# A change to a kernel

A Trainium2 kernel in raw Bass. Each change is traced through the code before it is run; then its result is given, and at the end why.

## The inputs

From the reference program:

~~~python
D_MODEL = 1024
BATCH = 1
SEQ = 256
DEPTH = 2
DEC_BATCH = 8
DEC_SEQ = 8
PAST_LEN = 2048
PAGE_SIZE = 128
BRANCH_W = D_MODEL
N_BRANCH = 3
D_FF = ((8 * D_MODEL // 3 + 127) // 128) * 128
CHUNK = 128
EPS = 1e-6
RET_HEADS = 8
RET_DK = BRANCH_W // RET_HEADS
RET_DV = BRANCH_W // RET_HEADS
RET_GN_EPS = 1e-5
ROPE_BASE = 10000.0
SSM_HEADDIM = 64
SSM_HEADS = BRANCH_W // SSM_HEADDIM
SSM_GROUPS = 2
SSM_STATE = 128
CONV_W = 4
CONV_DIM = BRANCH_W + 2 * SSM_GROUPS * SSM_STATE
RWKV_HEADDIM = 64
RWKV_HEADS = BRANCH_W // RWKV_HEADDIM
LORA_W = 64
LORA_A = 64
LORA_G = 128
RWKV_PROJ = 3 * BRANCH_W + LORA_W + LORA_A + LORA_G
RWKV_GN_EPS = 64e-5
N_MEM = 256
X_HEADS = 4
X_HEAD_DIM = D_MODEL // X_HEADS
RET_PROJ = 4 * BRANCH_W
SSM_PROJ = BRANCH_W + CONV_DIM + SSM_HEADS
GATE_PROJ = N_BRANCH * D_MODEL
PROJ = RET_PROJ + SSM_PROJ + RWKV_PROJ + GATE_PROJ
PROJ_SPLITS = [RET_PROJ, RET_PROJ + SSM_PROJ, RET_PROJ + SSM_PROJ + RWKV_PROJ]
~~~

The reference program's inputs, by name, type and shape:

~~~text
x_prompt: float32 [1, 256, 1024]
x_sample: float32 [8, 8, 1024]
mem_prompt: float32 [1, 256, 1024]
state_ret: float32 [2, 8, 8, 128, 128]
state_ssm: float32 [2, 8, 16, 64, 128]
state_conv: float32 [2, 8, 3, 1536]
state_rwkv: float32 [2, 8, 16, 64, 64]
state_shift: float32 [2, 8, 1, 3328]
cache_mem_k: float32 [2, 8, 256, 4, 256]
cache_mem_v: float32 [2, 8, 256, 4, 256]
ffa_norm: float32 [2, 1024]
ffa_w1: float32 [2, 1024, 2816]
ffa_w3: float32 [2, 1024, 2816]
ffa_w2: float32 [2, 2816, 1024]
mix_norm: float32 [2, 1024]
w_in: float32 [2, 1024, 13072]
ssm_conv_w: float32 [2, 4, 1536]
ssm_conv_b: float32 [2, 1536]
ssm_dt_bias: float32 [2, 16]
ssm_a_log: float32 [2, 16]
ssm_d: float32 [2, 16]
ssm_norm: float32 [2, 1024]
rwkv_mu: float32 [2, 3328]
rwkv_w0: float32 [2, 1024]
rwkv_w_w2: float32 [2, 64, 1024]
rwkv_a0: float32 [2, 1024]
rwkv_w_a2: float32 [2, 64, 1024]
rwkv_w_g2: float32 [2, 128, 1024]
rwkv_k_k: float32 [2, 1024]
rwkv_k_a: float32 [2, 1024]
rwkv_r_k: float32 [2, 16, 64]
rwkv_lnx_g: float32 [2, 1024]
rwkv_lnx_b: float32 [2, 1024]
w_branch: float32 [2, 3, 1024, 1024]
w_out: float32 [2, 1024, 1024]
xattn_norm: float32 [2, 1024]
mem_norm: float32 [2, 1024]
xattn_wq: float32 [2, 1024, 1024]
xattn_wk: float32 [2, 1024, 1024]
xattn_wv: float32 [2, 1024, 1024]
xattn_wo: float32 [2, 1024, 1024]
ffb_norm: float32 [2, 1024]
ffb_w1: float32 [2, 1024, 2816]
ffb_w3: float32 [2, 1024, 2816]
ffb_w2: float32 [2, 2816, 1024]
final_norm: float32 [1024]
~~~

## The kernel

This version passes the check below. Parts that the changes do not touch are left out, as marked.

~~~python
from contextlib import ExitStack, nullcontext
import math
import numpy as np
import concourse.bass as bass
from concourse import mybir
from concourse.alu_op_type import AluOpType as ALU
F32, F32R = mybir.dt.float32, mybir.dt.float32r
ACT = mybir.ActivationFunctionType
AX_X = mybir.AxisListType.X
P = 128
D = 1024
KT = D // P
L = 2
TP = 256
NS, SL = 8, 8
# ... lines 16 to 22 left out
NX = 4
CB = 12
RT = 26
C64 = 64
NCH = TP // C64
LEVELS = 5
# ... lines 29 to 32 left out
PF = {}
# ... lines 34 to 51 left out
AHEAD = 2
# ... lines 53 to 60 left out
RANK = {_p: _i for _i, _p in enumerate(SPLIT)}
# ... lines 62 to 67 left out
def constants():
# ... lines 69 to 74 left out
    pos = np.concatenate([np.arange(TP), np.tile(PAST + np.arange(SL), NS)]).astype(np.float32)
    fr = np.float32(10000.0) ** (-np.arange(64, dtype=np.float32) / np.float32(64))
    ang = (pos[None, :] * fr[:, None].astype(np.float32)).astype(np.float32)
    c["cos"] = np.tile(np.cos(ang), (2, 1))
    c["sin"] = np.concatenate([np.sin(ang), -np.sin(ang)])
    c["eps"] = np.tile([[EPS, RET_EPS, RWKV_EPS, 10 * np.log(2)]], (P, 1))
# ... lines 81 to 95 stand in the diff
    c["seqcol"] = two(np.arange(64)[:, None] // SL == np.arange(NS)[None, :])
    seqrow = (np.arange(NS)[:, None] == np.arange(64)[None, :] // SL)
# ... lines 98 to 104 stand in the diff
    c["reset64"] = np.tile(r, (P, 1))
    r = np.ones(T)
    r[:TP:P] = 0
    r[TP::SL] = 0
# ... lines 109 to 133 left out
class Marks:
    def __init__(self, sem, names):
        self.sem = sem
        self.value = {n: i + 1 for i, n in enumerate(names)}
        self.hits = 0
        assert len(self.value) == len(names)
    def hit(self, name):
        self.hits += 1
        assert self.value[name] == self.hits, (name, self.value[name], self.hits)
        return self.hits
class Engine:
    def __init__(self, eng, own):
        self.eng, self.own, self.n = eng, own, 0
    def __call__(self, ins):
        self.n += 1
        ins.then_inc(self.own, 1)
        self.eng.wait_ge(self.own, self.n)
    def mark(self, ins, marks, name):
        value = marks.hit(name)
        ins.then_inc(marks.sem, 1)
        self.eng.wait_ge(marks.sem, value)
    def wait(self, marks, name):
        self.eng.wait_ge(marks.sem, marks.value[name])
    def restart(self):
        self.eng.sem_clear(self.own)
        self.n = 0
NORMS = ["ffa", "mix", "mem", "xattn", "ffb"]
SUMS = ["mix", "mem", "xattn", "ffb"]
PAIRS = {"ffa": "ffa13", "mix": "rwkv", "ret": "ret_out", "ssd": "ssd_out", "rwkv": "rwkv_out", "out": "out",
         "mem": "memk", "xattn": "xq", "xo": "xo", "ffb": "ffb13"}
PARTS = range(4)
# ... lines 165 to 170 stand in the diff
def two_ahead(first, then, n):
    return [(first, 0), (first, 1)] + [s for b in range(n) for s in ((then, b), (first, b + 2)) if s[1] < n]
def levels_of(c):
    return list(range(1, (SLEVELS if c == NCH else LEVELS) + 1))
def rwkv_steps(engine):
    out = []
    for c in range(NCH + 1):
# ... lines 178 to 202 stand in the diff
    if engine == "P":
        out += [("update", p) for p in range(KT)]
    return out
def ssd_steps(engine):
    out = {"P": ["tok"], "V": ["x", "u", "dt", "small", "tok", (0, "cumd")], "A": ["e", "ln", "exps", "negated"]}[engine]
# ... lines 208 to 228 left out
def ret_steps(engine):
# ... lines 230 to 233 left out
    steps = [(tb, q) for tb in range(3) for q in range(2)]
# ... lines 235 to 243 left out
UNITS = [("p", t, hd) for t in range(2) for hd in range(NX)] + [("s", b, 0) for b in SAMPLES]
def att_steps(engine):
    n, four = len(UNITS), 2 * NX + 3
# ... lines 247 to 263 left out
def build(nc, ins, outs):
    with ExitStack() as ctx:
# ... lines 266 to 277 left out
        omu = ctx.enter_context(nc.sbuf_tensor("omu", [P, RT], F32))
# ... lines 279 to 281 left out
        pendt = ctx.enter_context(nc.sbuf_tensor("chunk_decay", [P, KT * (NCH + NS)], F32))
        gp = ctx.enter_context(nc.psum_tensor("gemm_banks", [P, RING, 512], F32))
        mp = ctx.enter_context(nc.psum_tensor("mixer_banks", [P, 4, 512], F32))
        def bank(k):
            return mp[:, k, :] if k < 4 else gp[:, k - 4, :]
# ... lines 287 to 291 left out
        class Region:
            def __init__(self, at=0, end=AW):
                self.at, self.end = at, end
            def __call__(self, *dims):
                n = math.prod(dims)
                assert self.at + n <= self.end, (self.at, n, self.end)
                v = arena[:, self.at:self.at + n]
                self.at += n
                return split(v, *dims)
        def split(v, *dims):
            if len(dims) < 2:
                return v
            names = "abcdef"[:len(dims)]
            return v.rearrange(f"p ({' '.join(names)}) -> p {' '.join(names)}", **dict(zip(names, dims)))
        def K(name, lo=0, hi=P):
            a, n = CONST[name]
            return const[lo:hi, a:a + n]
        def PR(name, i=0, parts=P):
            a, _ = PF[name]
# ... lines 311 to 313 left out
        def rep(v, n):
            return v.unsqueeze(1).to_broadcast([v.shape[0], n, v.shape[1]])
        def head_rows(hh):
            return slice(64 * hh, 64 * hh + 64)
        def each(v, n):
            return v.unsqueeze(len(v.shape)).to_broadcast([*v.shape, n])
# ... lines 320 to 324 left out
        R = Region(0, X0)
# ... lines 326 to 332 left out
        R = Region(0, X0)
        merged = R(KT, T)
        gtmp = R(2, T)
        R = Region(2 * KT * T, X0)
# ... lines 337 to 342 left out
        R = Region(0, 6 * KT * T)
# ... lines 344 to 348 left out
        R = Region(6 * KT * T + KT * NMEM, X0)
# ... lines 350 to 356 left out
        R = Region()
        mixed = R(RT, T)
        S = split(flat(mixed)[:, 24 * T:24 * T + KT * C64], KT, C64)
        AR = R(KT, NCH + 1, 2, C64)
        assert R.at >= FF_END
        Bt = R(KT, T)
        bd = R(3, KT, 2 * C64)
        assert R.at + FT * T <= X0
        act_high = nc.alloc_sbuf_tensor_at("act_high", [P, FT, T], F32R, offset=arena_at + 4 * R.at)
        Btokbd, Ktokbd = bd[:, 0], bd[:, 2]
        lora_w = split(arena[:, RT * T:RT * T + 2 * D], 2, D)
        gain = split(arena[:, RT * T + 2 * D:RT * T + 2 * D + KT * T], KT, T)
# ... lines 369 to 377 stand in the diff
        pend, pends = split(pendt[:, 0:KT * NCH], KT, NCH), split(pendt[:, KT * NCH:], KT, NS)
        rr, kk_, vv = mixed[:, 0:8], mixed[:, 8:16], mixed[:, 16:24]
        wdad, gd = mixed[:, 24], mixed[:, 25]
        hsrc, hsize = {"rw": Bt}, {"rw": C64, "ret": P}
        def sample_state(b):
            return AR[:, :, b // 2, b % 2]
# ... lines 384 to 386 left out
        R = Region(0, AW - KT * T)
# ... lines 388 to 412 left out
        R = Region(AW - KT * T - CB * (NS + 1) * 3, AW - KT * T)
        conv_s = R(CB, NS, 3)
        R = Region(0, AW - KT * T)
# ... lines 416 to 440 left out
        dma = {n: (sem(n), 16 * c) for n, c in
# ... lines 442 to 449 left out
        final_root, final_inv, final_done = (sem(f"final_{n}") for n in ("root", "inv", "done"))
# ... lines 451 to 467 left out
        rw = {e: marks(f"rwkv_{n}", rwkv_steps(e)) for e, n in (("P", "products"), ("V", "vector"), ("A", "copies"))}
# ... lines 469 to 475 left out
        ss = {e: marks(f"ssd_{n}", ssd_steps(e)) for e, n in (("P", "products"), ("V", "vector"), ("A", "scalar"))}
        rt = {e: marks(f"ret_{n}", ret_steps(e)) for e, n in (("P", "products"), ("V", "vector"), ("A", "scalar"))}
        gate_open = marks("gate_sigmoids", [0, 1, 2])
        at = {e: marks(f"att_{n}", att_steps(e)) for e, n in (("P", "products"), ("V", "vector"), ("A", "scalar"))}
# ... lines 480 to 509 left out
        def _(sp):
            sp.dma_start(x, ins["x"]).then_inc(x_here, 16)
            sp.dma_start(const[:], ins["const"]).then_inc(x_here, 16)
            def load(layer, slot, src, at, wait):
# ... lines 514 to 516 left out
                sp.dma_start(ring[:, slot, 0:n], src[layer, at]).then_inc(w_here[slot], 16)
# ... lines 518 to 520 left out
            with sp.Fori(0, L) as layer:
                at8 = at2 = 0
                filled = []
                for name, count in SEGS:
                    src, at0 = (ins["w2"], at2) if name in ("ffa2", "ffb2") else (ins["w"], at8)
# ... lines 526 to 531 left out
                    done = 0
                    if b == 0:
                        for c in range(RING):
                            load(layer, c, src, c, None)
                        done = RING
# ... lines 537 to 565 left out
        def _(pool):
            def save(dst, src):
                pool.dma_start(dst, src).then_inc(dma["stored"][0], 16)
# ... lines 569 to 581 left out
            with pool.Fori(0, L) as l:
                n = 0
                pool.dma_start(par[:], ins["par"][l]).then_inc(dma["par_here"][0], 16)
                pool.dma_start(sh_in, ins["shift"][l]).then_inc(dma["shift_here"][0], 16)
# ... lines 586 to 588 left out
                pool.wait_ge(n_full.sem, n_full.value[("mix", PARTS[-1])])
                pool.dma_start(lora_w, ins["lora"][l]).then_inc(dma["lora_here"][0], 16)
                pool.dma_start(outs["x"], x).then_inc(dma["x_stored"][0], 16)
                fill("rwkv", AHEAD, RT // 2)
                arrived(pool, l, "x_stored")
                pool.dma_start(conv_s, ins["conv"][l]).then_inc(dma["conv_here"][0], 16)
                fill("rwkv", RT // 2, RT)
                fill("fill_rwkv", 0, AHEAD + 2)
# ... lines 597 to 607 stand in the diff
                    n += save(outs["s_rwkv"][l, b], sample_state(b))
                fill("fill_rwkv", 19, 20)
                first_weights("ssm")
# ... lines 611 to 616 left out
                pool.wait_ge(hn_v.sem, hn_v.value[("rw", "done")])
                pool.dma_start(z, outs["fill"][:, 0:KT]).then_inc(dma["z_back"][0], 16)
                for b in SAMPLES:
                    pool.dma_start(ssS[:, b], ins["ssm"][l, b]).then_inc(dma["ssd_states_here"][0], 16)
                pool.wait_ge(cv_first.sem, cv_first.value[CB - 1])
# ... lines 622 to 626 left out
                pool.wait_ge(ss["V"].sem, ss["V"].value[(1, "state")])
                n += save(outs["p_ssm"][l], sst)
                for t, b in enumerate(IN_PAIRS):
                    if t == NS // 2:
                        pool.wait_ge(ss["V"].sem, ss["V"].value["done"])
                        pool.dma_start(outs["ssd"], rb).then_inc(dma["ssd_stored"][0], 16)
                    pool.wait_ge(ss["V"].sem, ss["V"].value[("updated", t)])
# ... lines 634 to 637 left out
                pool.dma_start(qkvg[:, 16:32], outs["fill"][:, KT:3 * KT]).then_inc(dma["vg_back"][0], 16)
                pool.dma_start(rtab, ins["rettab"]).then_inc(dma["rettab_here"][0], 16)
                for b in SAMPLES:
                    pool.dma_start(Sr[:, b], ins["ret"][l, b]).then_inc(dma["ret_states_here"][0], 16)
                pool.wait_ge(rt["V"].sem, rt["V"].value[(1, 1, "out")])
                n += save(outs["p_ret"][l], Sp)
                for j in range(4):
                    if j == 1:
                        for s in range(STAGES):
                            pool.wait_ge(fill_stored[s], 16 * (FILLED // STAGES))
                        pool.wait_ge(hn_v.sem, hn_v.value[("ret", "done")])
                        pool.dma_start(gates[2], outs["fill"][:, 4 * KT:5 * KT]).then_inc(dma["gates_back"][0], 16)
                        arrived(pool, l, "ssd_stored")
                        arrived(pool, l, "x_stored")
                        pool.dma_start(rb_back, outs["ssd"]).then_inc(dma["ssd_back"][0], 16)
                    pool.wait_ge(rt["V"].sem, rt["V"].value[("update", j)])
                    for b in (j, j + 4):
                        n += save(outs["s_ret"][l, b], Sr[:, b])
                pool.dma_start(gates[1], outs["fill"][:, 3 * KT:4 * KT]).then_inc(dma["gates_back"][0], 16)
                arrived(pool, l, "stored", n)
                pool.dma_start(x, outs["x"]).then_inc(dma["x_back"][0], 16)
                pool.dma_start(mem, ins["mem"]).then_inc(dma["mem_here"][0], 16)
                def load_k(b):
                    pool.dma_start(kc[b], ins["kc"][l, b]).then_inc(dma[f"k_here{b}"][0], 16)
                def load_v(b):
                    pool.dma_start(vc[b], ins["vc"][l, b]).then_inc(dma[f"v_here{b}"][0], 16)
# ... lines 664 to 672 left out
                pool.wait_ge(low_here.sem, low_here.value[("xattn", PARTS[-1])])
# ... lines 674 to 676 left out
                pool.wait_ge(at["P"].sem, at["P"].value[("v", 1)])
# ... lines 678 to 682 left out
                for b in (6, 7):
                    pool.wait_ge(at["P"].sem, at["P"].value[("s", 2 * NX + b - 6)])
                    load_k(b)
                for b in (5, 6, 7):
                    pool.wait_ge(at["P"].sem, at["P"].value[("o", 2 * NX + b - 5)])
# ... lines 688 to 695 left out
        def _(pe):
            mm, tr = nc.tensor.matmul, nc.tensor.transpose
            def projection(seg, n=T, tag=None):
                b, count = BASE[seg], dict(SEGS)[seg]
                def chunk(s, c, first):
                    pe.wait_ge(weights_high, c + (RANK[b] + 1))
                    pe.wait_ge(psum_free, c + (b + 1))
                    slot, dst = (RANK[b] + s) % AHEAD, gp[:, s, 0:n]
# ... lines 704 to 751 left out
            def fill(seg, count):
                for c in range(filled[seg], filled[seg] + count):
# ... lines 754 to 761 left out
                    slot, dst = RANK[pos] % AHEAD, fill_bank(seg, c)
# ... lines 763 to 776 left out
            def second_ff(seg):
                b, g0 = BASE[seg], gate_base[seg]
                for c in range(FT):
# ... lines 780 to 782 left out
                    for j, i, k in here:
# ... lines 784 to 787 left out
                        dst, w = gp[:, i % RING, 0:T], slice(j * P, (j + 1) * P)
# ... lines 789 to 791 left out
                    for j, i, k in here:
                        dst, w = gp[:, i % RING, 0:T], slice(j * P, (j + 1) * P)
# ... lines 794 to 798 left out
            def hit(ins_, m, name):
                ins_.then_inc(m.sem, 1)
                m.hit(name)
            def need(m, name):
                pe.wait_ge(m.sem, m.value[name])
# ... lines 804 to 826 left out
            def gate_chunks(start, end):
                for c in range(start, end):
# ... lines 829 to 831 left out
                    slot, dst = RANK[pos] % AHEAD, gate_bank(c)
# ... lines 833 to 843 left out
            def rwkv():
# ... lines 845 to 849 left out
                need(pre_v, "done")
                V, A, M = rw["V"], rw["A"], rw["P"]
                i2 = K("ident2")
# ... lines 853 to 864 stand in the diff
                    def each_pair(g, name, f):
                        for p in range(4 * g, 4 * g + 4):
                            q = p - 4 * g
                            ins_ = f(p, q)
                        hit(ins_, M, (c, name, g))
                    def view(g, k, lo, n=C64):
                        return bank(4 * g + k)[:, lo:lo + 4 * n].rearrange("p (a b) -> p a b", b=n)
                    for g in GROUPS:
                        if c:
                            need(A, (c - 1, "sa", g))
                        elif g:
                            fill_evacuated("fill_rwkv")
                        for q in range(4):
                            p = 4 * g + q
# ... lines 879 to 921 stand in the diff
                            need(V, (c, ("x", SLEVELS), g))
                            def read(p, q):
                                for b in SAMPLES:
                                    for hh in range(2):
                                        r_ = head_rows(hh)
                                        ins_ = mm(split(view(g, 2, 0, 128)[r_, q], 2, C64)[:, :, b * SL:(b + 1) * SL],
                                                  sample_state(b)[r_, p], AR[r_, p, c, :, b * SL:(b + 1) * SL],
                                                  start=True, stop=True)
                                return ins_
                            each_pair(g, "read", read)
# ... lines 932 to 962 stand in the diff
                    need(V, (NCH, "done", g))
                tile_sums(hn_p, ("rw", "mean"), K("bones"), Bt)
                for p in range(KT):
# ... lines 966 to 976 left out
                        tile_sums(hn_p, ("rw", "var"), K("bones"), E)
# ... lines 978 to 980 left out
            def ssd():
# ... lines 982 to 1008 left out
                def y(tb, q):
                    n = TBS[tb][1]
                    need(V, (tb, "score", q))
                    if tb and q == 0:
                        need(V, (tb - 1, "yf"))
                    for j in range(4):
                        hd = 4 * q + j
                        ins_ = mm(bank((3, 6)[q // 2])[0:n, (hd % 8) * 64:(hd % 8 + 1) * 64], sco[0:n, q % 2, j, 0:n],
                                  xdt[0:n, hd * 64:(hd + 1) * 64], start=True, stop=True)
                    hit(ins_, M, (tb, "y", q))
                def read(tb):
# ... lines 1020 to 1024 left out
                    for g in range(2):
# ... lines 1026 to 1028 left out
                        else:
                            for b in IN_PAIRS:
                                rows = slice(32 * (b // 4), 32 * (b // 4) + 32)
                                ins_ = mm(bank(g)[rows, 0:512], Cm[:, g, b, rows], ssS[:, b, g * 512:(g + 1) * 512],
                                          start=(b % 4 == 0), stop=(b % 4 == 3), tile_position=(0, 32 * (b // 4)),
                                          skip_group_check=True)
# ... lines 1035 to 1101 left out
            def retention():
# ... lines 1103 to 1114 left out
                steps = [(tb, q) for tb in range(3) for q in range(2)]
# ... lines 1116 to 1125 left out
                def out(m):
# ... lines 1127 to 1131 left out
                    for j in range(4):
                        hd = 4 * q + j
                        o = bank(2 + m % 2)[:, j * n:(j + 1) * n]
                        vt = vtk[0:n, tb, hd * P:(hd + 1) * P]
# ... lines 1136 to 1141 left out
                    if tb == 2:
                        need(V, ("read", q))
                        heads4 = bank(2 + m % 2)[:, 0:4 * n].rearrange("p (a b) -> p a b", b=n)
                        for h in range(2):
                            ins_ = mm(heads4[:, :, 32 * h:32 * h + 32], otk[:, q, h * P:(h + 1) * P],
                                      K("ident").rearrange("p (a b) -> p a b", b=32), start=False, stop=True,
                                      skip_group_check=True)
# ... lines 1149 to 1248 left out
                for name, u in att_steps("P"):
# ... lines 1250 to 1285 left out
        def _(act_):
            A_ = Engine(act_, own_act)
            f = nc.scalar.activation
            def need(m, name):
                act_.wait_ge(m.sem, m.value[name])
# ... lines 1291 to 1352 left out
            def fill(seg, count):
                for c in range(filled[seg], filled[seg] + count):
# ... lines 1355 to 1358 left out
                    f(stage[:, i % STAGES], fill_bank(seg, c), ACT.Copy).then_inc(psum_free, 1)
# ... lines 1360 to 1401 left out
            def gate_copy(c):
# ... lines 1403 to 1405 left out
                f(gates[0][:, c], gate_bank(c), ACT.Copy).then_inc(psum_free, 1)
# ... lines 1407 to 1439 left out
            def rwkv():
                fill("fill_rwkv", PREP_FILLS - 4)
                need(pre_v, "done")
                act_.wait_ge(blocks_zeroed, 1)
                V, A, M = rw["V"], rw["A"], rw["P"]
                for c in range(NCH + 1):
# ... lines 1446 to 1476 stand in the diff
                b = BASE["ssm"]
                silus_at = {4: (0,), 5: (1, 2), 6: (3,), **{c: (c - 2,) for c in range(7, 13)}, 13: (11,)}
                silus_at[6] = (3, 4)
                silus_at[7] = (5,)
# ... lines 1481 to 1488 left out
                for c in range(1 + CB):
# ... lines 1490 to 1495 left out
                    else:
                        i = c - 1
                        if i >= 4:
                            act_.wait_ge(cv_a.sem, cv_a.value[i - 4])
# ... lines 1500 to 1562 left out
                for name, u in att_steps("A"):
# ... lines 1564 to 1638 left out
        def _(dve):
            V_ = Engine(dve, own_dve)
            tt, ts, stt = nc.vector.tensor_tensor, nc.vector.tensor_scalar, nc.vector.scalar_tensor_tensor
            copy = nc.vector.tensor_copy
            def need(m, name):
                dve.wait_ge(m.sem, m.value[name])
# ... lines 1645 to 1744 left out
            def rotate(s, i):
                cur, dst, swapped = gp[:, s, 0:T], qkvg[:, i, :], turned[:, s % 2]
# ... lines 1747 to 1750 left out
            def mix_tokens(s, i):
                dst, mu, om = mixed[:, i, :], PR("mu", i), omu[:, i:i + 1]
# ... lines 1753 to 1779 left out
            def prepare_rwkv(c):
# ... lines 1781 to 1806 left out
                if c == 24:
# ... lines 1808 to 1812 left out
                    V_(tt(kk_, kk_, LW, ALU.mult))
                if c == RT - 1:
                    V_.mark(tt(Bt, Bt, Aa, ALU.mult), pre_v, "mixed")
                    need(pre_p, "rks")
                    V_(tt(r0_, b0, v0, ALU.mult))
# ... lines 1818 to 1823 stand in the diff
                for i in range(KT):
# ... lines 1825 to 1830 stand in the diff
                    pre = "s_" if c == NCH else ""
# ... lines 1832 to 1932 stand in the diff
                    if p >= 2:
                        need(M, ("update", p - 2))
                    V_(tt(Vx[:, p % 2], rep(Vc[:, p], NS), each(K("seqcol"), C64), ALU.mult))
                    V_.mark(tt(SAx[:, p % 2], rep(SAc[:, p], NS), each(K("seqcol"), C64), ALU.mult), V, ("only", p))
                need(A, (NCH, "sa", GROUPS[-1]))
# ... lines 1938 to 2105 left out
            def retention():
# ... lines 2107 to 2120 left out
                steps = [(tb, q) for tb in range(3) for q in range(2)]
                def score(m):
# ... lines 2123 to 2128 left out
                    four = lambda v: v.rearrange("p (a b) -> p a b", b=n)
# ... lines 2130 to 2213 left out
                for name, u in att_steps("V"):
# ... lines 2215 to 2309 left out
def kernel(**inputs):
# ... lines 2311 to 2318 left out
    parts = [pair(_chunks(g["ffa_w1"]), _chunks(g["ffa_w3"])),
# ... lines 2320 to 2328 left out
    for name in ("ffa_norm", "mix_norm", "xattn_norm", "ffb_norm", "mem_norm", "ssm_norm", "k_k", "k_a", "r_k",
                 "lnx_g", "lnx_b", "w0", "a0", "mu", "conv_w", "conv_b", "final_norm", "ssm_d"):
        a, n = PF[name]
        src = {"final_norm": lambda: np.tile(g["final_norm"][None], (L, 1)),
# ... lines 2333 to 2362 left out
    ins = {k[3:]: nc.dram_tensor(k, v.shape, F32, kind="ExternalInput").ap() for k, v in arrays.items()}
# ... lines 2364 to 2368 left out
    rw = lambda a: t_(a.reshape(*a.shape[:-3], 2, 64, KT, C64), *range(a.ndim - 3), a.ndim - 1, a.ndim - 3, a.ndim,
                      a.ndim - 2).reshape(*a.shape[:-3], 16, 64, 64)
# ... lines 2371 to 2379 left out
    return tuple(np.ascontiguousarray(r) for r in res)
~~~

## The check

Each version is built for the chip and then run in the instruction-level simulator with its race detector on. The run must end, and the outputs must be finite and agree with the reference within bounds. A version can fail by a data race, a semaphore race, a deadlock, NaN or inf, wrong values, a read of memory that it has not written, or a refusal by the build. The simulator fills memory that was never written with NaN and refuses most reads of bytes that still belong to an earlier tile.

## Change 1, to the kernel above

~~~diff
--- before.py
+++ after.py
@@ -81,15 +81,12 @@
     s, t = np.arange(64)[:, None], np.arange(64)[None, :]
     two = lambda m: np.concatenate([m, m]).astype(np.float64)
     same = s // SL == t // SL
-    c["up"] = two(s < t)
-    c["lo"] = two(s > t)
-    c["upi"] = two(s <= t)
-    c["nupi"] = -two(s <= t)
-    c["s_up"] = two((s < t) & same)
-    c["s_lo"] = two((s > t) & same)
-    c["s_upi"] = two((s <= t) & same)
-    c["s_nupi"] = -two((s <= t) & same)
-    for m in range(LEVELS + 1):
+    first = -two((s // 2 == t // 2) & (s % 2 == 0) & (t % 2 == 1))
+    for pre, own in (("", s >= 0), ("s_", same)):
+        c[pre + "lo"] = two((s > t) & own)
+        c[pre + "xr"] = np.concatenate([first, -two((s <= t) & own)], axis=1)
+        c[pre + "kr"] = np.concatenate([two((s < t) & own), two((s <= t) & own)], axis=1)
+    for m in range(1, LEVELS + 1):
         b = 1 << m
         c[f"nm{m}"] = -two((s // (2 * b) == t // (2 * b)) & (s // b % 2 == 0) & (t // b % 2 == 1))
     c["nm0t"] = -two((s // 2 == t // 2) & (s % 2 == 1) & (t % 2 == 0))
@@ -98,7 +95,7 @@
     c["seqrow"] = np.tile(seqrow.reshape(1, -1), (P, 1))
     c["own4"] = i[:, None] % 32 // SL == np.arange(4)[None, :]
     c["ssdmask"] = (i[:, None] <= i[None, :])
-    c["s_ssdmask"] = np.concatenate([c["s_upi"][:64], np.zeros((64, 64))])
+    c["s_ssdmask"] = np.concatenate([c["s_kr"][:64, 64:], np.zeros((64, 64))])
     r = np.ones(T)
     r[:TP:C64] = 0
     r[TP::SL] = 0
@@ -165,6 +162,7 @@
 SQUARED = {"ffa2": 0, "out": KT, "xo": 2 * KT, "ffb2": 3 * KT}
 ADDED = {"ffa2": "mix", "out": "xattn", "xo": "ffb", "ffb2": "next"}
 GROUPS = (0, 1)
+RHS_AT = (3, 4)
 SAMPLES = list(range(NS))
 IN_PAIRS = [0, 4, 1, 5, 2, 6, 3, 7]
 TBS = [(0, 128), (128, 128), (256, 64)]
@@ -178,25 +176,31 @@
         def add(name, eng):
             if eng == engine:
                 out.extend((c, name, g) for g in GROUPS)
-        add("products", "P")
-        add("masked", "V")
+        if engine == "P":
+            out.extend((c, name, g) for g in GROUPS for name in ("tokens", "products"))
+        if engine == "V":
+            out.extend((c, name, g) for g in GROUPS for name in ("lower", "masked"))
         add("tokens", "A")
+        if c and engine == "A":
+            out.extend((c - 1, "scaled", g) for g in GROUPS)
         for m in levels_of(c):
             add(("ux", m), "P")
             add(("y", m), "V")
             add(("xy", m), "P")
             add(("x", m), "V")
+            if c < NCH and engine == "P" and m in RHS_AT:
+                out.extend((c, name, RHS_AT.index(m)) for name in ("cross", "rhs"))
         if c == NCH:
             add("read", "P")
             add("reads", "V")
-        add("early", "A")
-        if c == NCH:
-            add("cross", "P")
-        add("rhs", "P")
-        add("g", "V")
+            if engine == "P":
+                out.extend((c, name, g) for g in GROUPS for name in ("cross", "rhs"))
+        add("g", "A")
         add("solve", "P")
         add("sa", "A")
         add("out", "P")
+        if c < NCH:
+            add("y", "A")
         add("done", "V")
     if engine == "V":
         out += two_ahead("only", "updated", KT)
@@ -369,9 +373,14 @@
         assert RT * T + 2 * D + KT * T <= RT * T + KT * (NCH + 1) * 2 * C64
         r0 = Region(R.at)
         LW, Aa, E, E3 = [r0(KT, T) for _ in range(4)]
-        Xc, XTc, Yc, RBc, RKc, Vc, Gc, SAc, YS, Lc, LkTc, Ktok, Btok = [R(KT, C64) for _ in range(13)]
+        scan_at = R.at
+        XX, KR = R(2, 2, 4, C64), R(KT, 2, C64)
+        RBc, Vc, Gc, SAc, YS, Lc, Ktok, Btok = [R(KT, C64) for _ in range(8)]
+        Ys = R(LEVELS, KT, C64)
+        Xc, XTc = ([XX[:, p // 4, i, p % 4] for p in range(KT)] for i in range(2))
+        LkTc, RKc = ([KR[:, p, i] for p in range(KT)] for i in range(2))
         GSc = Lc
-        samples_xy = Region(R.at - 13 * KT * C64)
+        samples_xy = Region(scan_at)
         Vx, SAx = samples_xy(2, NS, C64), samples_xy(2, NS, C64)
         assert R.at <= AW - KT * T and r0.at <= AW - KT * T
         rw_g = rc
@@ -597,11 +606,13 @@
                 pool.wait_ge(pre_v.sem, pre_v.value["mixed"])
                 pool.dma_start(outs["shift"][l], sh_out).then_inc(dma["shift_stored"][0], 16)
                 fill("fill_rwkv", AHEAD + 2, PREP_FILLS + AHEAD)
-                for g in GROUPS:
-                    pool.wait_ge(rw["V"].sem, rw["V"].value[(NCH - 1, "done", g)])
+                for c in range(NCH):
+                    for g in GROUPS:
+                        pool.wait_ge(rw["V"].sem, rw["V"].value[(c, "done", g)])
+                    for b in (2 * c, 2 * c + 1):
+                        pool.dma_start(sample_state(b), ins["rwkv"][l, b]).then_inc(dma["rwkv_states_here"][0], 16)
+                pool.wait_ge(rw["A"].sem, rw["A"].value[(NCH - 1, "scaled", GROUPS[-1])])
                 n += save(outs["p_rwkv"][l], S)
-                for b in SAMPLES:
-                    pool.dma_start(sample_state(b), ins["rwkv"][l, b]).then_inc(dma["rwkv_states_here"][0], 16)
                 fill("fill_rwkv", PREP_FILLS + AHEAD, 19)
                 pool.wait_ge(rw["V"].sem, rw["V"].value[("updated", KT - 1)])
                 for b in SAMPLES:
@@ -853,12 +864,12 @@
                 def heads(dst, w, src, start=True, stop=True):
                     for hh in range(2):
                         r_ = head_rows(hh)
-                        ins_ = mm(dst[r_], w[r_], src[r_], start=start, stop=stop)
+                        ins_ = mm(dst[r_], w[r_], src[r_], start=start, stop=stop, skip_group_check=not start)
                     return ins_
-                def crossed(dst, w, src):
+                def crossed(dst, w, src, start=True, stop=True):
                     for hh in range(2):
                         r_ = head_rows(hh)
-                        ins_ = mm(dst[head_rows(1 - hh)], w[r_], src[r_], start=True, stop=True)
+                        ins_ = mm(dst[head_rows(1 - hh)], w[r_], src[r_], start=start, stop=stop, skip_group_check=not stop)
                     return ins_
                 for c in range(NCH + 1):
                     tc = slice(c * C64, (c + 1) * C64)
@@ -879,43 +890,53 @@
                             heads(view(g, 2, 0)[:, q], AR[:, p, c, 0], Bt[:, p, tc])
                             crossed(view(g, 3, 0)[:, q], vv[:, p, tc], i2)
                             heads(view(g, 2, 256)[:, q], Bt[:, p, tc], i2)
-                            crossed(view(g, 3, 256)[:, q], kk_[:, p, tc], i2)
+                            ins_ = crossed(view(g, 3, 256)[:, q], kk_[:, p, tc], i2)
+                        hit(ins_, M, (c, "tokens", g))
                         if c:
                             need(V, (c - 1, "done", g))
+                            need(A, (c - 1, "y", g))
                         def products(p, q):
                             ar = AR[:, p, c].rearrange("p a b -> p (a b)")
                             heads(view(g, 0, 0, 128)[:, q], Bt[:, p, tc], ar)
                             return crossed(view(g, 1, 0, 128)[:, q], kk_[:, p, tc], ar)
                         each_pair(g, "products", products)
-                    def early(g, p, q, steps):
-                        for step in steps:
-                            if step == "g":
-                                ins_ = crossed(view(g, 3, 256)[:, q], LkTc[:, p], Vc[:, p])
-                            if step == "y":
-                                ins_ = crossed(view(g, 1, 0)[:, q], Vc[:, p], RKc[:, p])
-                            if step == "state":
-                                ins_ = crossed(view(g, 0, 0)[:, q], Ktok[:, p], Vc[:, p])
-                        return ins_
+                    def rhs(g):
+                        gv, yv, state = view(g, 0, 256), view(g, 1, 256), view(g, 0, 0)
+                        pairs = [(q, 4 * g + q) for q in range(4)]
+                        for q, p in pairs:
+                            crossed(gv[:, q], LkTc[p], Vc[:, p], start=(q == 0), stop=False)
+                            ins_ = crossed(yv[:, q], Vc[:, p], RKc[p], start=(q == 0), stop=False)
+                        for q, p in pairs if c < NCH else []:
+                            ins_ = crossed(state[:, q], Ktok[:, p], Vc[:, p], start=False, stop=False)
+                        hit(ins_, M, (c, "cross", g))
+                        need(M, (c, "cross", g))
+                        if c and c < NCH:
+                            need(A, (c - 1, "scaled", g))
+                        for q, p in pairs:
+                            if c < NCH:
+                                ins_ = heads(gv[:, q], AR[:, p, c, 0], S[:, p], start=False)
+                            else:
+                                ins_ = heads(gv[:, q], GSc[:, p], i2, start=False)
+                        hit(ins_, M, (c, "rhs", g))
+                        for q, p in pairs if c < NCH else []:
+                            heads(yv[:, q], S[:, p], AR[:, p, c, 1], start=False, stop=False)
                     for m in levels_of(c):
                         for g in GROUPS:
                             if m == 1:
                                 need(A, (c, "tokens", g))
-                            if (m, g) == (5, 0):
-                                need(A, (c, "early", 0))
                             need(V, (c, "masked", g) if m == 1 else (c, ("x", m - 1), g))
-                            each_pair(g, ("ux", m), lambda p, q: heads(view(g, 3, 0)[:, q], Lc[:, p], Xc[:, p]))
+                            each_pair(g, ("ux", m), lambda p, q: heads(view(g, 3, 0)[:, q], Lc[:, p], Xc[p]))
                         for g in GROUPS:
                             need(V, (c, ("y", m), g))
                             def xy(p, q):
-                                ins_ = heads(view(g, 2, 0)[:, q], XTc[:, p], Yc[:, p])
-                                if (m, g) == (4, 0):
-                                    early(g, p, q, ("g", "y"))
-                                if (m, g) == (5, 1):
-                                    ins_ = early(g, p, q, ("g", "y"))
+                                Y = Ys[:, m - 1, p]
+                                ins_ = heads(view(g, 2, 0)[:, q], XTc[p], Y)
                                 if m < levels_of(c)[-1]:
-                                    ins_ = heads(view(g, 2, 256)[:, q], Yc[:, p], XTc[:, p])
+                                    ins_ = heads(view(g, 2, 256)[:, q], Y, XTc[p])
                                 return ins_
                             each_pair(g, ("xy", m), xy)
+                        if c < NCH and m in RHS_AT:
+                            rhs(RHS_AT.index(m))
                     if c == NCH:
                         arrived(pe, layer, "rwkv_states_here")
                         for g in GROUPS:
@@ -932,31 +953,18 @@
                     if c == NCH:
                         for g in GROUPS:
                             need(V, (c, "reads", g))
-                            each_pair(g, "cross", lambda p, q: early(g, p, q, ("g", "y")))
+                            rhs(g)
                     for g in GROUPS:
                         if c < NCH:
                             need(V, (c, ("x", LEVELS), g))
-                        need(A, (c, "early", g))
-                        def rhs(p, q):
-                            d = view(g, 3, 0)[:, q]
-                            if c == NCH:
-                                return heads(d, GSc[:, p], i2)
-                            ins_ = heads(d, AR[:, p, c, 0], S[:, p])
-                            early(g, p, q, ("state",))
-                            return ins_
-                        each_pair(g, "rhs", rhs)
-                    for g in GROUPS:
-                        need(V, (c, "g", g))
-                        each_pair(g, "solve", lambda p, q: heads(view(g, 2, 0)[:, q], Xc[:, p], Gc[:, p]))
+                        need(A, (c, "g", g))
+                        each_pair(g, "solve", lambda p, q: heads(view(g, 2, 0)[:, q], Xc[p], Gc[:, p]))
                     for g in GROUPS:
                         need(A, (c, "sa", g))
                         def out(p, q):
-                            y = view(g, 1, 256)[:, q]
+                            ins_ = heads(view(g, 1, 256)[:, q], SAc[:, p], RBc[:, p], start=False)
                             if c < NCH:
-                                heads(y, S[:, p], AR[:, p, c, 1], stop=False)
-                            ins_ = heads(y, SAc[:, p], RBc[:, p], start=(c == NCH))
-                            if c < NCH:
-                                ins_ = heads(view(g, 0, 256)[:, q], Btok[:, p], SAc[:, p])
+                                ins_ = heads(view(g, 0, 0)[:, q], Btok[:, p], SAc[:, p], start=False)
                             return ins_
                         each_pair(g, "out", out)
                 for g in GROUPS:
@@ -1446,31 +1454,37 @@
                     tc = slice(c * C64, (c + 1) * C64)
                     if c == 0:
                         fill("fill_rwkv", 4)
+                    def four(g, k, lo):
+                        return bank(4 * g + k)[:, lo:lo + 256].rearrange("p (a b) -> p a b", b=64)
                     for g in GROUPS:
-                        need(M, (c, "products", g))
+                        need(M, (c, "tokens", g))
                         gs = slice(4 * g, 4 * g + 4)
-                        b3 = bank(4 * g + 3)
-                        vt, kt = (b3[:, a:a + 256].rearrange("p (a b) -> p a b", b=64) for a in (0, 256))
-                        A_(f(Vc[:, gs], vt, ACT.Copy))
+                        vt, kt, bt = four(g, 3, 0), four(g, 3, 256), four(g, 2, 256)
+                        f(Vc[:, gs], vt, ACT.Copy)
                         if c < NCH:
-                            A_.mark(f(Ktok[:, gs], kt, ACT.Copy), A, (c, "tokens", g))
+                            f(Ktok[:, gs], kt, ACT.Copy)
+                            need(V, (c, "lower", g))
+                            A_.mark(f(Btok[:, gs], bt, ACT.Copy, scale=-1.0), A, (c, "tokens", g))
                         else:
-                            A_(f(Ktokbd[0:64, gs, 64:128], kt[0:64], ACT.Copy))
-                            A_.mark(f(Ktokbd[64:128, gs, 0:64], kt[64:128], ACT.Copy), A, (c, "tokens", g))
+                            f(Ktokbd[0:64, gs, 64:128], kt[0:64], ACT.Copy)
+                            f(Ktokbd[64:128, gs, 0:64], kt[64:128], ACT.Copy)
+                            need(V, (c, "lower", g))
+                            f(Btokbd[0:64, gs, 0:64], bt[0:64], ACT.Copy, scale=-1.0)
+                            A_.mark(f(Btokbd[64:128, gs, 64:128], bt[64:128], ACT.Copy, scale=-1.0), A, (c, "tokens", g))
+                    for g in GROUPS if c else ():
+                        need(V, (c - 1, "done", g))
+                        for p in range(4 * g, 4 * g + 4):
+                            ins_ = f(S[:, p], S[:, p], ACT.Copy, scale=pend[:, p, c - 1:c])
+                        A_.mark(ins_, A, (c - 1, "scaled", g))
                     for g in GROUPS:
-                        gs = slice(4 * g, 4 * g + 4)
-                        b3, b1 = (bank(4 * g + k)[:, a:a + 256].rearrange("p (a b) -> p a b", b=64) for k, a in ((3, 256), (1, 0)))
-                        if c < NCH:
-                            need(M, (c, ("xy", 4 + g), g))
-                            A_(f(Gc[:, gs], b3, ACT.Copy))
-                            A_.mark(f(Bt[:, gs, tc], b1, ACT.Copy), A, (c, "early", g))
-                        else:
-                            need(M, (c, "cross", g))
-                            A_.mark(f(Gc[:, gs], b3, ACT.Copy), A, (c, "early", g))
+                        need(M, (c, "rhs", g))
+                        A_.mark(f(Gc[:, 4 * g:4 * g + 4], four(g, 0, 256), ACT.Copy), A, (c, "g", g))
                     for g in GROUPS:
                         need(M, (c, "solve", g))
-                        sa = bank(4 * g + 2)[:, 0:256].rearrange("p (a b) -> p a b", b=64)
-                        A_.mark(f(SAc[:, 4 * g:4 * g + 4], sa, ACT.Copy), A, (c, "sa", g))
+                        A_.mark(f(SAc[:, 4 * g:4 * g + 4], four(g, 2, 0), ACT.Copy), A, (c, "sa", g))
+                    for g in GROUPS if c < NCH else ():
+                        need(M, (c, "out", g))
+                        A_.mark(f(Bt[:, 4 * g:4 * g + 4, tc], four(g, 1, 256), ACT.Copy), A, (c, "y", g))
                 rw_headnorm(E, E3, K("eps")[:, 2:3])
             def ssm_columns():
                 V, A = ss["V"], ss["A"]
@@ -1818,6 +1832,10 @@
                     V_.mark(tt(r1_, b1, v1, ALU.mult), pre_v, "bonus")
                     arrived(dve, layer, "x_stored")
                     arrived(dve, layer, "shift_stored")
+            def strided(v, *dims, skip=0):
+                return bass.AP(tensor=v.tensor, offset=v.offset + skip, ap=[list(v.ap[0])] + [list(d) for d in dims])
+            def halves(name):
+                return split(K(name), 2, C64).unsqueeze(1).to_broadcast([P, 4, 2, C64])
             def rwkv():
                 V, A, M = rw["V"], rw["A"], rw["P"]
                 V_.mark(nc.vector.memset(S, 0.0), pre_v, "done")
@@ -1825,6 +1843,7 @@
                     V_(stt(rr[:, i], rr[:, i], PR("lnx_b", i), rw_g[:, i], ALU.add, ALU.mult))
                 for i in range(KT):
                     V_(ts(rw_g[:, i], rw_g[:, i], PR("lnx_g", i), None, ALU.mult))
+                V_(nc.vector.memset(Ys, 0.0))
                 dve.wait_ge(blocks_zeroed, 1)
                 for c in range(NCH + 1):
                     tc = slice(c * C64, (c + 1) * C64)
@@ -1832,101 +1851,51 @@
                     lv = levels_of(c)
                     def bv(g, k, lo, n=C64):
                         return bank(4 * g + k)[:, lo:lo + 4 * n].rearrange("p (a b) -> p a b", b=n)
+                    def start_l(g):
+                        need(M, (c, "tokens", g))
+                        V_(tt(Lc[:, 4 * g:4 * g + 4], bv(g, 2, 0), rep(K(pre + "lo"), 4), ALU.mult))
+                        V_.mark(tt(XX[:, g, 1], bv(g, 2, 0), rep(K("nm0t"), 4), ALU.mult), V, (c, "lower", g))
                     def start_x(g):
-                        gs = slice(4 * g, 4 * g + 4)
                         need(M, (c, "products", g))
-                        V_(tt(Xc[:, gs], bv(g, 0, 0, 128)[:, :, 0:64], rep(K("nm0"), 4), ALU.mult))
-                        V_(tt(Lc[:, gs], bv(g, 2, 0), rep(K(pre + "lo"), 4), ALU.mult))
-                        V_.mark(tt(Xc[:, gs], Xc[:, gs], rep(K("ident2"), 4), ALU.add), V, (c, "masked", g))
-                    def start_xt(g):
-                        gs = slice(4 * g, 4 * g + 4)
-                        V_(tt(XTc[:, gs], bv(g, 2, 0), rep(K("nm0t"), 4), ALU.mult))
-                        bt = bv(g, 2, 256)
-                        if c < NCH:
-                            V_(ts(Btok[:, gs], bt, -1.0, None, ALU.mult))
-                        else:
-                            for hh in range(2):
-                                r_ = head_rows(hh)
-                                V_(ts(Btokbd[r_, gs, r_], bt[r_], -1.0, None, ALU.mult))
-                        V_(tt(XTc[:, gs], XTc[:, gs], rep(K("ident2"), 4), ALU.add))
-                    def mask_rb(g):
-                        gs = slice(4 * g, 4 * g + 4)
-                        V_(tt(RBc[:, gs], bv(g, 0, 0, 128)[:, :, 64:128], rep(K(pre + "nupi"), 4), ALU.mult))
-                    def mask_rk(g):
-                        gs = slice(4 * g, 4 * g + 4)
-                        V_(tt(RKc[:, gs], bv(g, 1, 0, 128)[:, :, 64:128], rep(K(pre + "upi"), 4), ALU.mult))
-                    def mask_lk(g):
-                        gs = slice(4 * g, 4 * g + 4)
-                        V_(tt(LkTc[:, gs], bv(g, 1, 0, 128)[:, :, 0:64], rep(K(pre + "up"), 4), ALU.mult))
+                        xr = strided(XX[:, g, 0, 0], (C64, 4), (RBc[:, 4 * g].offset - XX[:, g, 0, 0].offset, 2), (1, C64))
+                        V_(tt(xr, split(bank(4 * g)[:, 0:512], 4, 2, C64), halves(pre + "xr"), ALU.mult))
+                        x8 = XX[:, g].rearrange("p a b c -> p (a b) c")
+                        V_.mark(tt(x8, x8, rep(K("ident2"), 8), ALU.add), V, (c, "masked", g))
+                    def mask_kr(g):
+                        V_(tt(KR[:, 4 * g:4 * g + 4], split(bank(4 * g + 1)[:, 0:512], 4, 2, C64), halves(pre + "kr"), ALU.mult))
                     def y(m, g):
-                        gs = slice(4 * g, 4 * g + 4)
+                        b = 1 << m
                         need(M, (c, ("ux", m), g))
-                        V_.mark(tt(Yc[:, gs], bv(g, 3, 0), rep(K(f"nm{m}"), 4), ALU.mult), V, (c, ("y", m), g))
+                        dst, u, mask = (strided(v, (step, 4), (2 * b, 32 // b), (1, b), skip=b) for v, step in (
+                            (Ys[:, m - 1, 4 * g], C64), (bank(4 * g + 3), C64), (K(f"nm{m}"), 0)))
+                        V_.mark(tt(dst, u, mask, ALU.mult), V, (c, ("y", m), g))
                     def x(m, g):
-                        gs = slice(4 * g, 4 * g + 4)
+                        b = 1 << m
                         need(M, (c, ("xy", m), g))
-                        if m < lv[-1]:
-                            V_(tt(XTc[:, gs], XTc[:, gs], bv(g, 2, 256), ALU.add))
-                        V_.mark(tt(Xc[:, gs], Xc[:, gs], bv(g, 2, 0), ALU.add), V, (c, ("x", m), g))
-                    start_x(0)
-                    start_xt(0)
-                    start_x(1)
-                    y(1, 0)
-                    start_xt(1)
-                    y(1, 1)
-                    x(1, 0)
-                    x(1, 1)
-                    y(2, 0)
-                    mask_rb(0)
-                    y(2, 1)
-                    mask_rk(0)
-                    x(2, 0)
-                    x(2, 1)
-                    if c < NCH:
-                        y(3, 0)
-                        mask_lk(0)
-                        y(3, 1)
-                        mask_rb(1)
-                        x(3, 0)
-                        x(3, 1)
-                        y(4, 0)
-                        mask_rk(1)
-                        y(4, 1)
-                        mask_lk(1)
-                        x(4, 0)
-                        x(4, 1)
-                        y(5, 0)
-                        y(5, 1)
-                        x(5, 0)
-                        x(5, 1)
-                    else:
-                        mask_lk(0)
-                        mask_rb(1)
-                        mask_rk(1)
-                        mask_lk(1)
+                        parts = ((256 - b, 2), (2 * b, 128 // b), (1, b)) if m < lv[-1] else ((2 * b, 128 // b), (1, b))
+                        old, more = (strided(v, *parts, skip=b) for v in (XX[:, g, 0, 0], bank(4 * g + 2)))
+                        V_.mark(tt(old, old, more, ALU.add), V, (c, ("x", m), g))
+                    for g in GROUPS:
+                        start_l(g)
+                        start_x(g)
+                    for m in lv:
+                        for g in GROUPS:
+                            y(m, g)
+                        if m <= 2:
+                            mask_kr(m - 1)
+                        for g in GROUPS:
+                            x(m, g)
                     if c == NCH:
                         for g in GROUPS:
                             need(M, (c, "read", g))
                             rd = bv(g, 2, 0, 128)
-                            V_(copy(YS[:, 4 * g:4 * g + 4], rd[:, :, 64:128]))
-                            V_.mark(copy(GSc[:, 4 * g:4 * g + 4], rd[:, :, 0:64]), V, (c, "reads", g))
-                    if c == NCH:
-                        for g in GROUPS:
-                            gs = slice(4 * g, 4 * g + 4)
-                            need(M, (c, "cross", g))
-                            V_(tt(YS[:, gs], YS[:, gs], bv(g, 1, 0), ALU.add))
-                    for g in GROUPS:
-                        need(M, (c, "rhs", g))
-                        need(A, (c, "early", g))
-                        V_.mark(tt(Gc[:, 4 * g:4 * g + 4], Gc[:, 4 * g:4 * g + 4], bv(g, 3, 0), ALU.add), V, (c, "g", g))
+                            V_(copy(GSc[:, 4 * g:4 * g + 4], rd[:, :, 0:64]))
+                            V_.mark(copy(YS[:, 4 * g:4 * g + 4], rd[:, :, 64:128]), V, (c, "reads", g))
                     for g in GROUPS:
                         gs = slice(4 * g, 4 * g + 4)
                         need(M, (c, "out", g))
                         if c < NCH:
-                            V_(tt(S[:, gs], S[:, gs], bv(g, 0, 256), ALU.add))
-                            V_(tt(Bt[:, gs, tc], Bt[:, gs, tc], bv(g, 1, 256), ALU.add))
-                            V_(tt(S[:, gs], S[:, gs], bv(g, 0, 0), ALU.add))
-                            V_.mark(tt(S[:, gs], S[:, gs], each(pend[:, gs, c], C64), ALU.mult), V, (c, "done", g))
+                            V_.mark(tt(S[:, gs], S[:, gs], bv(g, 0, 0), ALU.add), V, (c, "done", g))
                         else:
                             V_.mark(tt(Bt[:, gs, tc], YS[:, gs], bv(g, 1, 256), ALU.add), V, (c, "done", g))
                 def only(p):
~~~

### Trace

1. Hunks in order.
- Constants: `up`, `upi`, `nupi`, `nm0` go; `xr`, `kr` (128 columns) arrive; `s_ssdmask` reads `s_kr[:64, 64:]`.
- `RHS_AT = (3, 4)`.
- `rwkv_steps`: new marks P `tokens`, `cross` (for c<4; it existed at c=4); V `lower`; A `scaled`, `g`, `y`.
- Region: `XX`, `KR`, eight tiles, `Ys`: 17 units of 512 floats instead of 13.
- Pool: state loads per chunk into `AR`; `p_rwkv` saved after A `scaled`.
- PE: `heads`/`crossed` flags; `rhs(g)` accumulates in banks 4g, 4g+1; `out` with `start=False`.
- ACT: `Btok`, scaling of `S`, `Gc`, `Bt` copies.
- DVE: `strided`, `halves`, `memset(Ys)`, merged masks, strided `y`/`x`.

2. Mark order against the lists.
- P, c<4: tokens0, products0, tokens1, products1, ux/xy per level, cross0/rhs0 after m=3, cross1/rhs1 after m=4, solve, out. The code hits in that order; c=4 gives read, then cross/rhs per g.
- V: lower0, masked0, lower1, masked1, y, x, reads, done: matches.
- A: tokens, scaled(c-1), g, sa, y (c<4 only): matches. A (3,"scaled",1), which Pool waits for, is hit in trip c=4. PE's `need(A,(c-1,"y",g))` has c-1≤3, so the key exists.

3. Can the waits form a cycle? In chunk c, A tokens g needs P tokens g and V lower g; V lower needs P tokens. PE products needs V done(c-1) and A y(c-1), both earlier in their streams. `rhs(0)` needs A scaled(c-1,0), which follows A tokens1, which needs V lower1, after masked0 and products0: all precede it on PE. Solve needs A g, which needs P rhs. `need(M,(c,"cross",g))` waits for PE's own previous matmul. No cycle.

4. PSUM banks, chunk c.
- Bank 4g+2: V reads columns 0:256 in `start_l`, A reads 256:512 only after `need(V,(c,"lower",g))`. PE rewrites it in `xy` after `need(A,(c,"tokens",g))` at m=1.
- Bank 4g+3: A reads after P tokens; `ux` overwrites after the same A wait. Next chunk's token matmuls follow `need(A,(c-1,"sa",g))`, after V x5 and y5.
- Bank 4g: V reads in `start_x`; `rhs` writes after V masked. A reads `four(g,0,256)` after P rhs; the trailing `yv` matmuls go to bank 4g+1. `out` writes after A sa, later than A g. V done reads after P out; products(c+1) waits for done.
- Bank 4g+1: `mask_kr(0)` runs before x(1,0), `mask_kr(1)` before x(2,0). PE waited for x(2,0) at ux3 and x(3,1) at ux4, before `rhs(0)` and `rhs(1)`. At c=4 `reads` orders it. A's y read is closed by `need(A,(c-1,"y",g))`.

5. Written-bits. The Trainium skill, PSUM — Partial Sum Buffer, states that a first matmul clears the bits of its whole bank on the quadrants it writes, and later ones overwrite where clear and add where set. `gv[:,0]` with `start=True` writes rows 64:128 (hh=0) then 0:64, so all four quadrants of bank 4g are cleared once. q=1..3 (columns 320:512) and `state` (0:256) find clear bits and overwrite the stale products. `heads(gv…, start=False)` and the `Btok` matmul add. Bank 4g+1 likewise. No other start hits these banks until the next products. At c=4, `yv` = V·RK + SA·RB, then V adds `YS`: the old sum.

Row tiles: `crossed` writes rows 64:128 from operand rows 0:64, `heads` writes them from operand rows 64:128. For `gv` and `yv` the self-wait on `cross` separates the two. `state` crossed precedes `cross` too. For c<4 `out` uses `heads` after `heads`, the same tile per quadrant; at c=4 the self-wait on `cross` separates its `heads` from the crossed `yv`.

`stop`/`skip_group_check` mix: `heads(yv, start=False, stop=False)` skips the check; crossed with `stop=False` skips. Every matmul in these groups has the skip set.

6. Strided patterns. `xr`: dims (64,4),(Δ,2),(1,64); half 0 is `XX[:,g,0,q]`, half 1 is `RBc[:,4g+q]`. Δ for g=0: XX 1024 + KR 1024 = 2048; g=1: 2048+256−512 = 1792; both fit the 16-bit step. The source order q, half, column matches `halves`. `first` equals old `nm0` (b=1), and is unaffected by `same` since pairs stay inside a sequence.
- `y`, m=1: b=2, columns 2,3,6,7,…,62,63, those with t//b odd, exactly the support of `nm1`. m=5: columns 32:64. Mask end: 32+31=63, in range. Other columns stay zero from the memset, and each level keeps its own `Ys[m-1]`.
- `x`: update XT.T@Y is nonzero on odd-block columns: skip=b over 256 columns. Y.T@XT has columns indexed by s with even block (rows of Y nonzero, XT block diagonal at size b). Part 1 starts at b+256−b = 256, even blocks. m=1 last element: 256+4·63+1=509. In `XX[:,g]` offset 256 is XT, in bank 4g+2 column 256 is the second product. Correct.

7. State scaling. V done(c) leaves S unscaled; A scales with `pend[:,p,c-1:c]` after V done(c-1); `rhs` reads S after A scaled; V's next add follows out(c), after rhs. c=0 reads the memset S, behind `pre_v "done"`. The save waits for scaled(3,1), which follows scaled(3,0) on A. The eight-pair ACT loop touches disjoint slices.

8. Unmarked ACT copies ahead of the `tokens` mark (`Vc`, `Ktok`, `Ktokbd`, the first `Btokbd`). They carry no increment; the later marked instruction of the same strict-FIFO queue does. Previous readers of `Vc`, `Ktok`, `Btok` are PE matmuls of chunk c−1, before P tokens(c). `Vx` reads `Vc` after A (4,"sa"). `bd` writes stay behind `blocks_zeroed`.

9. Pool loads. `sample_state(2c)`, `(2c+1)` are `AR[:,:,c]`; its last readers are the `yv` matmuls of chunk c, before out(c), which V done(c) waits for. DMA count stays 8. `Vx`/`SAx` cover 2048 floats = `XX`+`KR`, formerly four tiles of equal total.

10. Does `memset(Ys)` overlap live data? `r0` spans 4·8·320 = 10240 floats from `scan_at`: LW 0–2560, Aa –5120, E –7680, E3 –10240. `Ys` lies at 2048+4096 = 6144 to 8704, over E and E3; the old tiles ended at 6656, and 8704<10240, so the space assert holds. The memset is now the first write there and follows only DVE's own work, including `pre_v "done"`. DVE's earlier accesses are ordered by `V_` self-waits. A PE read of this region in preparation is covered if it feeds `pre_p "rks"`, which V waits for before "bonus". Which engine last reads E, E3 in preparation is in lines left out. PE first reads `Ys` after V y. Afterwards headnorm writes E after (4,"done").

`Bt` chunk c is now written by A y; PE `tile_sums` after V (4,"done") is behind `need(A,(3,"y",g))` in chunk 4's products.

11. Weighing. Mark lists, banks, written-bits, strides and state order all close. The riskiest new accesses are the mixed-row-tile accumulation in `gv`/`yv`, closed by `need(M,(c,"cross",g))`, and the `Ys` memset over E/E3, whose earlier readers are partly unprinted. No printed line shows a fault, so the forecast is a pass, with a data race the likeliest alternative.

Verdict before the run: it passes the check (chance of passing: 66 in 100).

### Result

The version passed the check. It also gave the right result on a Trainium2 chip.

## Why change 1 passed

A near version failed with a data race:

~~~text
PsumBankConflict: PSUM bank conflict (core 0): PE WRITE(mixer_banks) and the earlier PE WRITE(mixer_banks) both use PSUM bank 4, partitions 0-31, and nothing orders them: the earlier instruction is PE instruction #2873 and engine PE is only synchronized with PE instructions through #2817. PSUM collision: two Tensor Engine matmuls from different row tiles (stationary operands at SBUF partitions 64 and 0, tiling mode 64x64) write the same PSUM bank quadrant (partitions 0-63 and 0-63) without ordering. The PE array runs different row tiles of one tiling mode concurrently; on trn2 this is NRT error 1004 (PSUM_COLLISION) at 4 or more fp32 columns per matmul and silently wrong sums at 1-2 columns. [cut]
~~~

From that version to this one:

~~~diff
--- before.py
+++ after.py
@@ -190,9 +190,10 @@
             add(("x", m), "V")
             if c < NCH and engine == "P" and m in RHS_AT:
-                out.append((c, "rhs", RHS_AT.index(m)))
+                out.extend((c, name, RHS_AT.index(m)) for name in ("cross", "rhs"))
         if c == NCH:
             add("read", "P")
             add("reads", "V")
-            add("rhs", "P")
+            if engine == "P":
+                out.extend((c, name, g) for g in GROUPS for name in ("cross", "rhs"))
         add("g", "A")
         add("solve", "P")
@@ -905,7 +906,9 @@
                         for q, p in pairs:
                             crossed(gv[:, q], LkTc[p], Vc[:, p], start=(q == 0), stop=False)
-                            crossed(yv[:, q], Vc[:, p], RKc[p], start=(q == 0), stop=False)
+                            ins_ = crossed(yv[:, q], Vc[:, p], RKc[p], start=(q == 0), stop=False)
                         for q, p in pairs if c < NCH else []:
-                            crossed(state[:, q], Ktok[:, p], Vc[:, p], start=False, stop=False)
+                            ins_ = crossed(state[:, q], Ktok[:, p], Vc[:, p], start=False, stop=False)
+                        hit(ins_, M, (c, "cross", g))
+                        need(M, (c, "cross", g))
                         if c and c < NCH:
                             need(A, (c - 1, "scaled", g))
~~~

The change lets `crossed` and `heads` matmuls add into the same PSUM columns: `gv` and `state` in bank 4g, `yv` in bank 4g+1. `crossed` writes `dst[head_rows(1 - hh)]` from `w[r_]`, so partitions 0:64 come from operand rows 64:128. `heads` writes `dst[r_]` from `w[r_]`, so the same partitions come from rows 0:64. The Trainium skill, PSUM — Partial Sum Buffer, states that different row tiles may not use one bank at the same time and that software must synchronise them. The message agrees.

`hit(ins_, M, (c, "cross", g))` attaches an increment to the last crossed matmul. Matmuls complete in program order, so `need(M, (c, "cross", g))` holds every later `heads` matmul until all crossed writes have landed.

The near version lacks both lines. Its message names bank 4, partitions 0-31, and stationary operands at partitions 64 and 0. It also names `mixer_banks`, which is `mp`, and `bank(k)` takes `mp` only for k below 4. So PSUM bank 4 is presumably `mp[:, 0, :]`, placed after the `gemm_banks`: `bank(4 * g)` for g=0. The pair is likely a `crossed` write into `gv` or `state` (#2873) and the first `heads(gv[:, q], AR[:, p, c, 0], S[:, p], start=False)`. In the kernel before the change, crossed and direct sums were kept apart and VectorE added them.

The trace in hindsight. Step 5 decided it: it named the mixed row tiles in `gv` and `yv` and closed them with the self-wait on `cross`, the lines the near version lacks.

Step 5, "Every matmul in these groups has the skip set": true for the `rhs` and `out` groups.



Step 10 rested on left-out lines for the last readers of E and E3 before `memset(Ys, 0.0)`. Step 4 did not say that `bank(4)` to `bank(7)` are `gp` banks, which work in left-out lines also uses. The pass with the race detector on settles the `Ys` doubt for the simulated run.

To carry over. When a change moves a sum into PSUM accumulation, check for each bank quadrant which SBUF partitions the operands of each matmul start at. Where they differ (0 and 64 here) in one tiling mode, TensorE queue order is not enough, and a wait that covers the earlier matmul's completion, or an explicit drain, must stand between the two groups.
